# A change to a kernel

A Trainium2 kernel in raw Bass. Each change is traced through the code before it is run; then its result is given, and at the end why.

## The inputs

From the reference program:

~~~python
D_MODEL = 1024
BATCH = 1
SEQ = 128
DEPTH = 2
DEC_BATCH = 1
DEC_SEQ = 512
PAST_LEN = 128
GRID_W = 64
POOL_WINDOWS = (2, 4, 8, 16)
POOL_GROUP = 128
POOL_WIDTH = POOL_GROUP * len(POOL_WINDOWS)
N_HEADS = 8
QK_NOPE = 64
QK_ROPE = 32
QK_HEAD = QK_NOPE + QK_ROPE
V_HEAD = 64
Q_RANK = 384
KV_RANK = 256
ATTN_WIDTH = N_HEADS * V_HEAD
MIX_WIDTH = POOL_WIDTH + ATTN_WIDTH
IN_WIDTH = POOL_WIDTH + Q_RANK + KV_RANK + QK_ROPE
N_EXPERTS = 16
N_GROUPS = 4
EXPERTS_PER_GROUP = N_EXPERTS // N_GROUPS
TOP_K = 2
D_EXPERT = 256
ROPE_BASE = 10000.0
EPS = 1e-6
Q_BLOCK = 128
kernel_name = 'hybrid_pool_mla_moe_diffusion_step'
_drawn_inputs = setup_inputs
def setup_inputs(seed: int = 0) -> dict:
    key = jax.random.key(seed)
    ks = jax.random.split(key, 32)
    def nrm(k, shape, s):
        return jax.random.normal(k, shape, jnp.float32) * s
    def gain(k, shape):
        return 1.0 + 0.05 * jax.random.normal(k, shape, jnp.float32)
    return {
        'x_prompt': nrm(ks[0], (BATCH, SEQ, D_MODEL), 1.0),
        'x_sample': nrm(ks[1], (DEC_BATCH, DEC_SEQ, D_MODEL), 1.0),
        'cache_ckv': nrm(ks[2], (DEC_BATCH, DEPTH, PAST_LEN, KV_RANK), 1.0),
        'cache_krope': nrm(ks[3], (DEC_BATCH, DEPTH, PAST_LEN, QK_ROPE), 1.0),
        'c': nrm(ks[4], (DEC_BATCH, D_MODEL), 1.0),
        'c_ctx': nrm(ks[5], (D_MODEL,), 1.0),
        'ada_w': nrm(ks[6], (DEPTH, D_MODEL, 6 * D_MODEL), 0.5 * D_MODEL ** -0.5),
        'ada_b': nrm(ks[7], (DEPTH, 6 * D_MODEL), 0.02),
        'norm1_g': gain(ks[8], (DEPTH, D_MODEL)),
        'norm2_g': gain(ks[9], (DEPTH, D_MODEL)),
        'w_in': nrm(ks[10], (DEPTH, D_MODEL, IN_WIDTH), D_MODEL ** -0.5),
        'pool_w': nrm(ks[11], (DEPTH, len(POOL_WINDOWS), POOL_GROUP, POOL_GROUP), POOL_GROUP ** -0.5),
        'pool_scale': gain(ks[12], (DEPTH, POOL_WIDTH)),
        'q_a_norm_g': gain(ks[13], (DEPTH, Q_RANK)),
        'w_uq': nrm(ks[14], (DEPTH, Q_RANK, N_HEADS * QK_HEAD), Q_RANK ** -0.5),
        'kv_a_norm_g': gain(ks[15], (DEPTH, KV_RANK)),
        'w_ukv': nrm(ks[16], (DEPTH, KV_RANK, N_HEADS * (QK_NOPE + V_HEAD)), KV_RANK ** -0.5),
        'q_norm_g': gain(ks[17], (DEPTH, QK_HEAD)),
        'k_norm_g': gain(ks[18], (DEPTH, QK_HEAD)),
        'w_out': nrm(ks[19], (DEPTH, MIX_WIDTH, D_MODEL), MIX_WIDTH ** -0.5),
        'router_w': nrm(ks[20], (D_MODEL, N_EXPERTS), D_MODEL ** -0.5),
        'router_b': nrm(ks[21], (N_EXPERTS,), 0.01),
        'w_gate': nrm(ks[22], (DEPTH, N_EXPERTS, D_MODEL, D_EXPERT), D_MODEL ** -0.5),
        'w_up': nrm(ks[23], (DEPTH, N_EXPERTS, D_MODEL, D_EXPERT), D_MODEL ** -0.5),
        'w_down': nrm(ks[24], (DEPTH, N_EXPERTS, D_EXPERT, D_MODEL), D_EXPERT ** -0.5),
    }
def setup_inputs(seed=0):
    import zlib
    import numpy as np
    out = dict(_drawn_inputs(seed))
    spreads = {}
    factors = {'cache_ckv': 2.916,
     'cache_krope': 5.507,
     'q_a_norm_g': 6.488,
     'q_norm_g': 8.0,
     'k_norm_g': 8.0}
    for name, (base, spread) in spreads.items():
        noise = np.random.default_rng([zlib.crc32(name.encode()), seed]).standard_normal(out[name].shape)
        drawn = base * np.exp(spread * noise) if base else spread * noise
        out[name] = jnp.asarray(drawn.astype(out[name].dtype))
    for name, factor in factors.items():
        out[name] = (out[name] * factor).astype(out[name].dtype)
    return out
~~~

## The kernel

This version passes the check below. Parts that the changes do not touch are left out, as marked.

~~~python
from contextlib import ExitStack
import numpy as np
import concourse.bass as bass
from concourse import mybir
F32 = mybir.dt.float32
F16 = mybir.dt.float16
I32 = mybir.dt.int32
U32 = mybir.dt.uint32
ALU = mybir.AluOpType
ACT = mybir.ActivationFunctionType
AX = mybir.AxisListType
P = 128
DEPTH = 2
D = 1024
DC = D // P
SEQ, DEC = 128, 512
NT = (SEQ + DEC) // P
NTOK = NT * P
GRID_W = 64
WINDOWS = (2, 4, 8, 16)
NG = len(WINDOWS)
POOLW = NG * P
H = 8
NOPE, ROPE, VH = 64, 32, 64
QH = NOPE + ROPE
QR, KVR = 384, 256
QC, KC = QR // P, KVR // P
INW = POOLW + QR + KVR + ROPE
NE, EG, GE = 16, 4, 4
DE = 256
EPS = 1e-6
SCALE = 1.0 / float(np.sqrt(QH))
NKT = NT + 1
NLK = NKT - 1
CTX = NKT - 1
NPIECE = 6
HALF = 512
CH = 64
NSTEP = 18
# ... lines 40 to 46 stand in the diff
    UNITS += [(1 + 2 * (g_ % 2) + i, 2 * (g_ // 2) + hh, g_) for i in range(2) for hh in range(2)]
NU = len(UNITS)
LAST_OF = {UNITS[n][2]: n for n in range(NU)}
PV_AT = {LAST_OF[g_] + 3: g_ for g_ in range(-1, NGRP)}
GAP = 16
PW = GAP + SEQ + GAP + DEC + GAP
# ... lines 53 to 66 left out
def constants():
    cols, at = [], {}
# ... lines 69 to 71 left out
        at[name] = (sum(c.shape[1] for c in cols), a.shape[1])
# ... lines 73 to 95 left out
    def half(name, a):
# ... lines 97 to 101 left out
    half("row", np.tile(i[None, :], (P, 1)))
    half("step", np.tile(np.arange(NSTEP)[None], (P, 1)))
# ... lines 104 to 112 left out
def step_kernel(nc, x_prompt, x_sample, cache_ckv, cache_krope, c, c_ctx, ada_w, ada_b, norm1_g, norm2_g, w_in, pool_w,
# ... lines 114 to 116 left out
    with es:
# ... lines 118 to 123 left out
        big = sb("big", [P, 39552])
# ... lines 125 to 163 left out
        ident = k_("ident")
# ... lines 165 to 172 left out
        def at(lo, *shape):
            return view(big, lo, shape)
        crow = part_s[0:16, 0:P]
# ... lines 176 to 199 stand in the diff
        ckvT = [at(29440 + 256 * i, KC, P) for i in range(2)]
        cn = [at(29952 + 640 * i, QR + KVR) for i in range(2)]
        qn = at(31232, H, QH)
        kn = at(32000, H, QH)
        xn = [at(32768 + D * i, D) for i in range(2)]
# ... lines 205 to 208 left out
        rq = [at(36992 + 128 * i, H, 16) for i in range(4)]
# ... lines 210 to 216 stand in the diff
        probT = [flat[:, 0:2 * NLK * 2 * P].rearrange("p (a k n) -> p a k n", a=2, n=2 * P),
                 big[:, 34688:34688 + 2 * NLK * 2 * P].rearrange("p (a k n) -> p a k n", a=2, n=2 * P)]
        rwg = at(37248, DC * 2, NE).rearrange("p (k c) e -> p k c e", c=2)
        gate = at(37504, 2, D)
# ... lines 221 to 229 stand in the diff
        lgt = view(big, rt + 2750, (NT, NE))
        cmp8 = view(big, rt + 160, (NT * EG, GE, 2 * GE))
        wsel = view(big, rt + 800, (NT * EG, GE))
        rank = view(big, rt + 880, (NT * EG, GE))
# ... lines 234 to 242 left out
        nb = view(big, rt + 1670, (NE,))
        endb = view(big, rt + 1690, (NE,))
        startx = view(big, rt + 1710, (NE + 1,))
        ecmp = view(big, rt + 1730, (NCHUNK, NE))
# ... lines 247 to 252 stand in the diff
        oneb = big[:, rt + 3480:rt + 3480 + 2 * NT * NSTEP // 2].bitcast(F16).rearrange("p (j n) -> p j n", n=NSTEP)
        slot_a = big[:, rt + 3610:rt + 3620].bitcast(U32)
# ... lines 255 to 262 stand in the diff
        bank = [es.enter_context(nc.psum_tensor(f"bank{i}", [P, HALF], F32)) for i in range(4, 8)]
        pair = [es.enter_context(nc.psum_tensor(f"pair{i}", [P, 2 * HALF], F32)) for i in range(2)]
        tb4, tb5, o6, a7 = bank
        kv_bank = [o6, a7]
# ... lines 267 to 275 left out
        ld_win, ld_winp, ld_small, ld_uq, ld_ukv = (sem(n) for n in ("ld_win", "ld_winp", "ld_small", "ld_uq", "ld_ukv"))
# ... lines 277 to 280 left out
        ld_w = [sem(f"ld_w{s}") for s in range(RING)]
# ... lines 282 to 286 left out
        def lsem(name, count):
            per_layer[name] = (sem(name), count)
            return per_layer[name][0]
        dv, pl = sem("dve_chain"), sem("pool_chain")
        x_sq, x_rs, h_ready = lsem("x_sq", 3 * NT), lsem("x_rs", 2 * NT), lsem("h_ready", 2 * NT)
        t_mm, t_a, t_d = (lsem(n, NTURN) for n in ("t_mm", "t_a", "t_d"))
        xt_mm, xt_a, xt_d = lsem("xt_mm", 2 * NT), lsem("xt_a", NT + 1), lsem("xt_d", NT)
        r_nb, r_one, r_gate = lsem("r_nb", 1), lsem("r_one", 2), lsem("r_gate", 1)
        r_mm, r_l, r_e = lsem("r_mm", 3), lsem("r_l", 2), lsem("r_e", 2)
        col2_mm, col2_ev, rwg_s, off_mm, off_s = (lsem(n, c) for n, c in (
            ("col2_mm", 2), ("col2_ev", 2), ("rwg_s", 1), ("off_mm", 2), ("off_s", 2)))
        ld_gn2, ld_pw = sem("ld_gn2"), sem("ld_pw")
        h_st = [lsem("h_st0", 48), lsem("h_st1", 32)]
        in_mm, in_act, in_dve = (lsem(n, NT + NG) for n in ("in_mm", "in_act", "in_dve"))
        low_sq, low_r = (lsem(n, NT) for n in ("low_sq", "low_r"))
        q_mm, q_sq, q_ss, q_rs, q_n, q_rd = (lsem(n, NT) for n in ("q_mm", "q_sq", "q_ss", "q_rs", "q_n", "q_rd"))
        kv_mm, k_sq, k_ss, k_rs, v_cp, k_n, k_rd, krr_s = (lsem(n, NT + 1) for n in (
            "kv_mm", "k_sq", "k_ss", "k_rs", "v_cp", "k_n", "k_rd", "krr_s"))
        keep_s, keep_out, pool_z = lsem("keep_s", 1), lsem("keep_out", 16), lsem("pool_z", 1)
        pool_d, pool_mm, pool_ea, pool_ed = (lsem(n, NG) for n in ("pool_d", "pool_mm", "pool_ea", "pool_ed"))
        s_sc, s_mx, s_exp, s_nm, s_pt, s_pta, s_ptb = (lsem(n, NU) for n in (
# ... lines 308 to 315 stand in the diff
                    for l in range(DEPTH)]
        moe_in = [sem(f"g_in_{l}") for l in range(DEPTH)]
        def passed(s, l):
            return next((n for t, n in per_layer.values() if t is s), 0) * l
        ctx_of = lambda t: 0 if t == 0 else 1
        key_tile = lambda t: CTX if t == 0 else t
        KV_ORDER = [0] + [key_tile(t) for t in range(NT)]
# ... lines 323 to 325 left out
        def _(sp):
# ... lines 327 to 336 left out
            def ada_rows(gi, k):
                layer, g = GROUPS[gi]
# ... lines 339 to 345 stand in the diff
                    sp.dma_start(dst, src[l].rearrange("(a n) -> a n", a=1).broadcast_to([P, dst.shape[1]]))\
                      .then_inc(ld_small, 16)
                sp.dma_start(kr[:, 0, :], cache_krope[0, l]).then_inc(ld_small, 16)
                if l > 0:
# ... lines 350 to 359 stand in the diff
            sp.dma_start(crow[0:8], c_ctx.rearrange("(k p) -> k p", p=P)).then_inc(ld_cond, 16)
# ... lines 361 to 363 left out
            for k in range(DC):
# ... lines 365 to 369 left out
                sp.dma_start(first_w[k], ada_rows(0, k)).then_inc(ld_first[k // 2], 16)
# ... lines 371 to 373 left out
            for s in range(RING):
                sp.sem_inc(ld_w[s], 48)
            rest = y_rows[NSTEP_MIN * P:, :].rearrange("(t p) (a n) -> p t a n", p=P, n=P)
            sp.wait_ge(ld_cond, 16 * 3)
            for t in range(NSTEP - NSTEP_MIN):
                sp.dma_start(rest[:, t], ident.unsqueeze(1).broadcast_to([P, DC, P])).then_inc(y_fill, 16)
            for l in range(DEPTH):
# ... lines 381 to 391 left out
                def spread(dst, gi, lo, count):
                    for c2 in range(2):
                        row = mod_rows[gi, c2, lo:lo + D].rearrange("(a n) -> a n", a=1)
                        sp.dma_start(dst[:, c2, :], row.broadcast_to([P, D])).then_inc(count, 16)
                vw = lay[l]
                sp.wait_ge(t_mm, L(t_mm) + NTURN)
                if l == 0:
                    sp.wait_ge(ada_cs, 1)
                    sp.dma_start(gn1[:, :], norm1_g[1].rearrange("(k p) -> p k", p=P), allow_slow_non_contiguous=True)\
                      .then_inc(ld_gn1, 16)
                sp.dma_start(vw.pw[:, :, :], pool_w[l].rearrange("g p n -> p g n")).then_inc(ld_pw, 16)
                for n, gi in enumerate(LAYER_GROUPS[l]):
                    load_ada(gi, 0)
                    load_ada(gi, 1)
                    if n > 0:
# ... lines 407 to 410 left out
                sp.wait_ge(s_pv, L(s_pv) + 1)
                for h in range(2):
                    sp.dma_start(vw.wo[h][:, :, :], w_out[l, :, h * HALF:(h + 1) * HALF]
                                 .rearrange("(k p) n -> p k n", p=P)).then_inc(ld_wo[h], 16)
                sp.wait_ge(mod_st, 64 * l + 32)
                sp.wait_ge(c_x, NT * l)
                spread(gate, 3 * l + 1, 0, ld_gate)
                rows_out(LAYER_GROUPS[l][-1])
                sp.wait_ge(s_sc, L(s_sc) + NU)
                sp.wait_ge(mod_st, 64 * (l + 1))
                spread(vw.S, 3 * l + 1, D, ld_sg)
                spread(vw.G, 3 * l + 2, 0, ld_sg)
# ... lines 423 to 447 stand in the diff
                    load_expert(e)
                if l + 1 < DEPTH:
                    load_layer(l + 1, expert_done)
# ... lines 451 to 457 left out
        def _(pe):
            mm, tr = nc.tensor.matmul, nc.tensor.transpose
# ... lines 460 to 462 left out
            tr(a7[:, 0:16], crow, ident[0:16, 0:16]).then_inc(cond_t, 1)
# ... lines 464 to 496 left out
            for l in range(DEPTH):
                vw = lay[l]
                groups = LAYER_GROUPS[l]
                def turn(kind, n):
# ... lines 501 to 508 left out
                    elif kind == "low":
                        if n == 0:
                            pe.wait_ge(ld_small, (l + 1) * (6 * 16))
                            src = cache_n
                        else:
# ... lines 514 to 516 left out
                            src = cn[(n - 1) % 2][:, QR:QR + KVR]
# ... lines 518 to 650 left out
                def weigh(g):
                    pe.wait_ge(s_pta, L(s_pta) + LAST_OF[g] + 1)
                    pe.wait_ge(s_ptb, L(s_ptb) + LAST_OF[g] + 1)
                    if g < 0:
                        pe.wait_ge(k_sq, L(k_sq) + NT + 1)
                        pe.wait_ge(v_cp, L(v_cp) + NT + 1)
                        pe.wait_ge(k_rd, L(k_rd) + NT + 1)
                        for h in range(H):
                            m = mm(o6[VH * (h % 2):VH * (h % 2) + VH, (h // 2) * P:(h // 2 + 1) * P],
                                   vw.V[:, CTX, h * VH:(h + 1) * VH], vw.probT_c[:, h, :], start=True, stop=True,
                                   tile_position=(0, VH * (h % 2)), skip_group_check=True)
                        m.then_inc(s_pv, 1)
                        return
                    hp, half = divmod(g, 2)
                    if half == 0:
                        pe.wait_ge(s_oc, L(s_oc) + 1 + hp)
                    for kt in range(NLK):
                        for hh in range(2):
                            h = 2 * hp + hh
                            m = mm(o6[VH * hh:VH * hh + VH, half * 2 * P:(half + 1) * 2 * P], vw.V[:, kt, h * VH:(h + 1) * VH],
                                   probT[g % 2][:, hh, kt, :], start=(kt == 0), stop=(kt == NLK - 1),
                                   tile_position=(0, VH * hh), skip_group_check=True)
                    m.then_inc(s_pv, 1)
                def ada_columns2(i):
# ... lines 675 to 701 left out
                pe.wait_ge(pool_ea, L(pool_ea) + NG)
                pe.wait_ge(pool_ed, L(pool_ed) + NG)
                def turn_x(j):
                    n, t = divmod(j, NT)
                    pe.wait_ge(op_x, L(op_x) + j + 1)
# ... lines 707 to 718 left out
                def logits(t):
                    return o6[:, t * NE:(t + 1) * NE] if t < 3 else pair[1][:, (4 - t) * HALF:(4 - t) * HALF + NE]
                def route(t, ks):
                    if ks[0] == 0:
                        pe.wait_ge(rwg_s, L(rwg_s) + 1)
                    last = t if ks[-1] < 4 else NT + t
# ... lines 725 to 731 stand in the diff
                if l == 0:
# ... lines 733 to 739 left out
                for j in range(2 * NT):
# ... lines 741 to 750 left out
                    m.then_inc(op_mm, 1)
# ... lines 752 to 762 left out
                route(3, range(4, DC)).then_inc(r_mm, 1)
                turn_x(2 * NT - 1)
                route(4, range(4, DC)).then_inc(r_mm, 1)
                pe.wait_ge(r_mask, L(r_mask) + 1)
# ... lines 767 to 774 left out
                m.then_inc(r_tot, 1)
# ... lines 776 to 779 left out
                m.then_inc(r_pe1, 1)
                g_in = moe_in[l]
                b_t, b_ta, b_td, b_sil, b_act, b_at, b_atc, b_ya, b_yd, gate_mm, up_mm, dn_mm, b_st, *w_s = by_layer[l]
                def turn_rows(ks):
                    for k in ks:
                        m = tr(pair[0][:, k * P:(k + 1) * P], xg[:, k * P:(k + 1) * P], ident)
# ... lines 786 to 795 stand in the diff
                            for h in range(2):
                                m = mm(dst[CH * h:CH * h + CH, 0:DE], xgT[:, k, CH * h:CH * h + CH],
                                       weights(h, k * 2 * DE + lo, DE), start=(k == 0), stop=(k == DC - 1),
# ... lines 799 to 805 stand in the diff
                    pe.wait_ge(w_gd, n + 1)
                    gate_up(tb4, 0).then_inc(gate_mm, 1)
# ... lines 808 to 829 stand in the diff
                                       tile_position=(0, CH * h), skip_group_check=True)
                    m.then_inc(dn_mm, 1)
# ... lines 832 to 838 stand in the diff
                    step(i, False)
                step(n_more, True)
        @block.scalar
        def _(act):
# ... lines 843 to 846 left out
            f(condT[:, :, 0:2], a7[:, 0:16].rearrange("p (c k) -> p k c", k=DC), ACT.Silu).then_inc(cond_s, 1)
# ... lines 848 to 852 left out
            def scale_first(l, t):
                comb = lay[l].comb
                act.wait_ge(c_in[t], (l + 1) * 32)
                f(comb[2 * t], comb[2 * t], ACT.Copy, scale=gates2[:, t:t + 1]).then_inc(c_hi, 1)
            for l in range(DEPTH):
                vw = lay[l]
                def evac_h(t):
                    i = TURN_AT["h", t]
                    act.wait_ge(t_mm, L(t_mm) + i + 1)
                    cols, src = slice(t * P, (t + 1) * P), tb4[:, :].rearrange("p (k n) -> p k n", n=P)
# ... lines 863 to 879 left out
                def low_squares(t):
# ... lines 881 to 883 left out
                    src = in_bank(t)
                    f(sq_cq, src[:, 0:QR], ACT.Square, accum_out=low_ss[:, t, 0:1])
                    f(sq_ckv, src[:, HALF:HALF + KVR], ACT.Square, accum_out=low_ss[:, t, 1:2]).then_inc(low_sq, 1)
                    f(kr[:, key_tile(t), :], src[:, HALF + KVR:HALF + KVR + ROPE], ACT.Copy).then_inc(in_act, 1)
                def u_evac(n):
# ... lines 889 to 891 left out
                    f(vw.u[:, G_ORDER[n], LAT0:LAT0 + DEC], pair[0][:, 0:DEC], ACT.Copy).then_inc(in_act, 1)
# ... lines 893 to 900 left out
                def kv_read(j):
                    kt = KV_ORDER[j]
# ... lines 903 to 905 left out
                    f(sq_kr, kr[:, kt, :], ACT.Square, accum_out=kr_ss[:, kt:kt + 1])
                    for n in range(2):
                        m = f(sq_k[:, 4 * n:4 * n + 4, :],
                              kv_bank[n][:, :].rearrange("p (h d) -> p h d", d=P)[:, :, 0:NOPE], ACT.Square)
                    m.then_inc(k_sq, 1)
                    for n in range(2):
                        m = f(vw.V[:, kt, n * 256:(n + 1) * 256].rearrange("p (h d) -> p h d", d=VH),
                              kv_bank[n][:, :].rearrange("p (h d) -> p h d", d=P)[:, :, NOPE:P], ACT.Copy)
                    m.then_inc(v_cp, 1)
                if l == 0:
                    for t in range(NT):
# ... lines 917 to 1001 left out
                def evac_x(j):
# ... lines 1003 to 1009 stand in the diff
                    act.wait_ge(op_x, L(op_x) + j + 1)
# ... lines 1011 to 1013 left out
                def store_h2(t):
                    act.wait_ge(h_ready, L(h_ready) + NT + t + 1)
                    act.dma_start(h2_rows[t * P:(t + 1) * P, :], xn[t % 2]).then_inc(h_st[t % 2], 16)
# ... lines 1017 to 1035 left out
                def rows_copy(n):
                    act.wait_ge(b_t, n)
                    f(xgT[:, 0:4, :], pair[0][:, 0:HALF].rearrange("p (k n) -> p k n", n=P), ACT.Copy).then_inc(b_ta, 1)
# ... lines 1039 to 1057 stand in the diff
                        gu(0).then_inc(w_g, 1)
                        gu(1).then_inc(w_u, 1)
# ... lines 1060 to 1063 left out
                    f(yb[:, 0:HALF], pair[1][:, 0:HALF], ACT.Copy).then_inc(b_ya, 1)
                    act.wait_ge(b_ya, n + 2)
                    act.wait_ge(b_yd, n + 2)
# ... lines 1067 to 1075 stand in the diff
                n_more = act.value_load(n_more_s[0:1, 0:1], min_val=NSTEP_MIN - 1, max_val=NSTEP - 1)
                gu, down = half_weights(0)
# ... lines 1078 to 1083 stand in the diff
                act.wait_ge(b_st, n_more * 16 + 32)
                act.sem_inc(y_done, 1)
# ... lines 1086 to 1088 left out
        def _(pool):
            tt, ts = nc.gpsimd.tensor_tensor, nc.gpsimd.tensor_scalar
# ... lines 1091 to 1093 left out
            for l in range(DEPTH):
                vw = lay[l]
                def link(ins):
                    ins.then_inc(pl, 1)
                    chain[0] += 1
                    pool.wait_ge(pl, chain[0])
                def row_rs(j):
                    pool.wait_ge(x_sq, L(x_sq) + j + 1)
                    link(ts(ss[:, j:j + 1], ss[:, j:j + 1], 1.0 / D, EPS, ALU.mult, ALU.add))
                    tt(rs[:, j:j + 1], ss[:, j:j + 1], mhalf[:, 0:1], ALU.pow).then_inc(x_rs, 1)
# ... lines 1104 to 1108 left out
                def rope_key(j):
                    kt = KV_ORDER[j]
# ... lines 1111 to 1127 left out
                def head_rs_of(j, which):
                    s_ = head_ss[:, j % 2, which, :]
                    if which == 1:
                        kt = KV_ORDER[j]
# ... lines 1132 to 1134 left out
                def pool_group(g):
                    if g == G_ORDER[0]:
                        pool.wait_ge(pool_z, L(pool_z) + 1)
                    src, bufs = vw.u[:, g, :], (vw.pa, vw.pb)
                    link(tt(vw.pa[:, 1:PW], src[:, 0:PW - 1], src[:, 1:PW], ALU.add))
                    for lv in range(1, g + 1):
                        r, lo = 1 << (lv - 1), 1 << lv
# ... lines 1142 to 1226 left out
        def _(ve):
# ... lines 1228 to 1233 left out
            def link(ins):
                ins.then_inc(dv, 1)
                chain[0] += 1
                ve.wait_ge(dv, chain[0])
            def combine(l, t):
                comb = lay[l].comb
# ... lines 1240 to 1258 left out
            def columns_out(gi):
# ... lines 1260 to 1262 left out
                src = a7[:, 0:32].rearrange("p (k j c) -> p k j c", j=4, c=2)
# ... lines 1264 to 1271 left out
            for l in range(DEPTH):
                vw = lay[l]
                groups = LAYER_GROUPS[l]
                def norm(t):
# ... lines 1276 to 1278 left out
                    v.tensor_scalar(xn[t % 2], x[:, t, :], rs[:, t:t + 1], None, ALU.mult).then_inc(h_ready, 1)
                def norm2(t):
                    ve.wait_ge(x_rs, L(x_rs) + NT + t + 1)
                    if t >= 2:
                        ve.wait_ge(h_st[t % 2], L(h_st[t % 2]) + 16 * (t // 2))
# ... lines 1284 to 1286 left out
                    v.tensor_tensor(xn[t % 2], xn[t % 2], vw.S[:, c2, :], ALU.add).then_inc(h_ready, 1)
                def gain_half(n):
                    cols = slice(n * HALF, (n + 1) * HALF)
                    return v.tensor_tensor(xn[0][:, cols], x[:, NT - 1, cols], vw.G[:, 1, cols], ALU.mult)
                def evac_h(t):
                    ve.wait_ge(t_mm, L(t_mm) + TURN_AT["h", t] + 1)
                    cols, src = slice(t * P, (t + 1) * P), tb5[:, :].rearrange("p (k n) -> p k n", n=P)
                    c2 = ctx_of(t)
                    for k in range(4):
                        m = v.tensor_scalar(actT[:, 4 + k, cols], src[:, k, :], gcol[:, 4 + k, c2:c2 + 1],
                                            scol[:, 4 + k, c2:c2 + 1], ALU.mult, ALU.add)
                    m.then_inc(t_d, 1)
                def evac_x(j):
# ... lines 1300 to 1306 stand in the diff
                    ve.wait_ge(in_act, L(in_act) + t + 1)
# ... lines 1308 to 1311 left out
                    src, to = in_bank(t), cn[t % 2]
                    stt = v.scalar_tensor_tensor
# ... lines 1314 to 1363 left out
                def k_norm(j):
                    kt = KV_ORDER[j]
# ... lines 1366 to 1504 left out
                tt, ts, red, stt = v.tensor_tensor, v.tensor_scalar, v.tensor_reduce, v.scalar_tensor_tensor
                def scale_logits(t):
                    ve.wait_ge(r_mm, L(r_mm) + max(1, t - 1))
                    ve.wait_ge(x_rs, L(x_rs) + NT + t + 1)
                    src = o6[:, t * NE:(t + 1) * NE] if t < 3 else pair[1][:, (4 - t) * HALF:(4 - t) * HALF + NE]
# ... lines 1510 to 1536 left out
                for j in range(2 * NT):
                    n, t = divmod(j, NT)
# ... lines 1539 to 1552 stand in the diff
                        v.memset(startx[:, 0:1], 0.0)
                    if 6 <= j <= 8:
                        norm2(j - 6)
                    if j == 8:
# ... lines 1557 to 1562 left out
                        ve.wait_ge(h_st[0], L(h_st[0]) + 16 * 2)
                        link(gain_half(0))
                ve.wait_ge(op_x, L(op_x) + 2 * NT)
# ... lines 1566 to 1571 left out
                select(2, 3, NT).then_inc(r_mask, 1)
                ve.wait_ge(dv, after_gain)
                stt(xn[0], xn[0], rs[:, 2 * NT - 1:2 * NT], vw.S[:, 1, :], ALU.mult, ALU.add).then_inc(h_ready, 1)
# ... lines 1575 to 1599 left out
                v.tensor_copy(idx, pair[1][:, 0:NSTEP]).then_inc(r_idx, 1)
                link(ts(fin, ends, 1.0, None, ALU.add))
                link(ts(fin, fin, 1, None, ALU.logical_shift_right))
                ts(n_more_s, fin[:, NE - 1:NE], -1.0, None, ALU.add).then_inc(r_fin, 1)
# ... lines 1604 to 1616 left out
                ve.sem_inc(r_gate, 1)
                b_t, b_ta, b_td, b_sil, b_act, b_at, b_atc, b_ya, b_yd, gate_mm, up_mm, dn_mm, b_st, *w_s = by_layer[l]
                def rows_copy(n):
                    ve.wait_ge(b_t, n)
                    v.tensor_copy(xgT[:, 4:8, :], pair[0][:, HALF:2 * HALF].rearrange("p (k n) -> p k n", n=P)).then_inc(b_td, 1)
# ... lines 1622 to 1639 stand in the diff
                        gu(0).then_inc(w_g, 1)
                        gu(1).then_inc(w_u, 1)
                    ve.wait_ge(dn_mm, n + 1)
                    if not last:
                        down().then_inc(w_d, 1)
# ... lines 1645 to 1659 stand in the diff
            for t in range(NT):
# ... lines 1661 to 1665 left out
    table, at = constants()
# ... lines 1667 to 1679 left out
~~~

## The check

Each version is built for the chip and then run in the instruction-level simulator with its race detector on. The run must end, and the outputs must be finite and agree with the reference within bounds. A version can fail by a data race, a semaphore race, a deadlock, NaN or inf, wrong values, a read of memory that it has not written, or a refusal by the build. The simulator fills memory that was never written with NaN and refuses most reads of bytes that still belong to an earlier tile. The race detector takes semaphore waits and drains, with what follows from them, as order. Queue order serves between TensorE's matmuls and transposes, except in the row-tile case below; on another engine it does not order a compute instruction's write after an earlier compute instruction's read, whatever the distance. It also counts as data races, when nothing orders them, two engines on one PSUM bank and 32-partition quadrant, reads included; two matmuls from different row tiles of one tiling mode into one bank and quadrant; and two Pool instructions in which different Q7 cores both read or both write the same 16 partitions, the cores being counted from each operand's start partition. A wait on an engine's compute instruction covers its earlier compute instructions. Most reads of SBUF or PSUM bytes last written under another tensor's name are refused, padding included.

## Change 1, to the kernel above

~~~diff
--- before.py
+++ after.py
@@ -40,7 +40,7 @@
 NSTEP_MIN = 2 * NTOK // P
 NCHUNK = 2 * NSTEP
 NSLOT = NSTEP * P
-RING = 4
+RING = 5
 NGRP = H
 UNITS = [(0, h, -1) for h in range(H)]
 for g_ in range(NGRP):
@@ -176,24 +176,23 @@
         class Views:
             pass
         def layer_views(l):
-            a, b = 0, 14336
             vw = Views()
-            vw.win_q = at(a, DC, INW - POOLW)
-            vw.wukv = at(a + 5376, KC, H * (NOPE + VH))
-            vw.wuq = at(a + 7424, QC, H * QH)
-            vw.win_p = at(a + 9728, DC, POOLW)
-            vw.u = at(a, NG, PW)
-            vw.pa, vw.pb = at(a + NG * PW, PW), at(a + (NG + 1) * PW, PW)
-            vw.pw = at(a + 4128, NG, P)
-            vw.probT_c = at(a + 12320, H, P)
-            vw.wo = [at(a + 6144 + 4096 * n, DC, HALF) for n in range(2)]
-            vw.comb = [at(b + D * i, D) for i in range(2 * NT)]
-            vw.qT = at(b, H, NTOK)
-            vw.kT = at(b + 5120, H, NKT * P)
-            vw.V = at(b + 11264, NKT, H * VH)
-            vw.S, vw.G, vw.gain = at(b, 2, D), at(b + 2048, 2, D), at(b + 4096, D)
-            vw.out_s = [at(b + 5120 + HALF * i, HALF) for i in range(4)]
-            vw.xT = at(b + 7168, DC, NTOK)
+            vw.win_q = at(12288, DC, INW - POOLW)
+            vw.wukv = at(17664, KC, H * (NOPE + VH))
+            vw.wuq = at(19712, QC, H * QH)
+            vw.win_p = at(24576, DC, POOLW)
+            vw.u = at(12288, NG, PW)
+            vw.pa, vw.pb = at(12288 + NG * PW, PW), at(12288 + (NG + 1) * PW, PW)
+            vw.pw = at(16416, NG, P)
+            vw.wo = [at(16928, DC, HALF), at(24576, DC, HALF)]
+            vw.comb = [at(D * i, D) for i in range(2 * NT)]
+            vw.qT = at(0, H, NTOK)
+            vw.kT = at(6144, H, NKT * P)
+            vw.V = at(22016, NKT, H * VH)
+            vw.probT_c = at(5120, H, P)
+            vw.S, vw.G, vw.gain = at(0, 2, D), at(2048, 2, D), at(4096, D)
+            vw.out_s = [at(5120 + HALF * i, HALF) for i in range(2)]
+            vw.xT = [at(22016, 4, NTOK), at(18432, 4, NTOK)]
             return vw
         lay = [layer_views(l) for l in range(DEPTH)]
         cqT = [at(28672 + 384 * i, QC, P) for i in range(2)]
@@ -210,7 +209,7 @@
         sq_q, sq_k, sq_kr = at(37504, H, QH), at(38272, H, NOPE), at(38784, ROPE)
         sq_cq, sq_ckv = at(38816, QR), at(39200, KVR)
         rope_t = at(39456, 2, ROPE)
-        first_w = [at(14336 + 2048 * k, 4, HALF) for k in range(DC)]
+        first_w = [at(2048 * k if k < 6 else 28672 + 2048 * (k - 6), 4, HALF) for k in range(DC)]
         ada_ring = [at(28672 + 2048 * i, 4, HALF) for i in range(2)]
         prob = [at(32768 + 640 * i, NLK, P) for i in range(3)]
         flat = actT[:, :, :].rearrange("p a b -> p (a b)")
@@ -221,9 +220,17 @@
         wring = at(0, RING, 6144)
         wgu = [at(6144 * s, DC, 2 * DE) for s in range(RING)]
         wd = [at(6144 * s + 4096, 2, D) for s in range(RING)]
-        half_gu = at(24576, 4096)
-        half_d = at(29696, 2 * D)
+        half_gu = flat[:, 0:4096]
+        half_d = at(30720, 2 * D)
         fin = fin_s[:, :]
+        def fifths(n):
+            return (n * 13) >> 6
+        def slot_of(e):
+            return (e + 1) % RING
+        def loads_of(s, e):
+            return fifths(e + (RING + 1 - s if s > 0 else 1)) * 48
+        def loads_before(s, l):
+            return 48 + l * 48 * sum(slot_of(e) == s for e in range(NE))
         rt = 28672
         sel_s = view(big, rt, (NT * EG, GE))
         sig = view(big, rt + 80, (NT * EG, GE))
@@ -247,6 +254,7 @@
         idx = big[:, 35600:35600 + NSTEP].bitcast(U32)
         ech = big[:, 35620:35620 + NCHUNK].bitcast(I32)
         n_more_s = big[:, 35680:35681].bitcast(I32)
+        eslot = big[:, 35690:35690 + NCHUNK].bitcast(I32)
         slot_p = big[:, rt + 2690:rt + 2695].bitcast(F16)
         slot_q = big[:, rt + 2700:rt + 2705].bitcast(F16)
         onep = big[:, rt + 2840:rt + 3480].bitcast(F16).rearrange("p (j n) -> p j n", n=P)
@@ -255,8 +263,8 @@
         slot_b = big[:, rt + 3620:rt + 3630].bitcast(U32)
         prod = view(big, rt + 2520, (2, NT, NE))
         xg = xn[0]
-        xgT = at(28672, DC, P)
-        yb = at(31744, D)
+        xgT = flat[:, 4096:5120].rearrange("p (k n) -> p k n", n=P)
+        yb = xn[1]
         act_n = at(34816, DE)
         sil = at(35328, DE)
         acT = at(36992, 2, P)
@@ -308,8 +316,8 @@
             "s_sc", "s_mx", "s_exp", "s_nm", "s_pt", "s_pta", "s_ptb"))
         s_pv, s_oc = lsem("s_pv", 1 + NGRP), lsem("s_oc", 1 + NGRP // 2)
         op_mm, op_g, op_x = (lsem(n, 2 * NT) for n in ("op_mm", "op_g", "op_x"))
-        r_mask, r_tot, r_pe1, r_idx, r_ech, r_fin, y_done = (lsem(n, 1) for n in (
-            "r_mask", "r_tot", "r_pe1", "r_idx", "r_ech", "r_fin", "y_done"))
+        r_mask, r_tot, r_pe1, r_idx, r_ech, r_slot, r_fin, y_done = (lsem(n, 1) for n in (
+            "r_mask", "r_tot", "r_pe1", "r_idx", "r_ech", "r_slot", "r_fin", "y_done"))
         c_hi, c_x = lsem("c_hi", NT), lsem("c_x", NT)
         by_layer = [[sem(f"{n}{l}") for n in ("b_t", "b_ta", "b_td", "b_sil", "b_act", "b_at", "b_atc", "b_ya", "b_yd",
                                               "gate_mm", "up_mm", "dn_mm", "b_st", "w_ga", "w_gd", "w_ua", "w_ud", "w_da", "w_dd")]
@@ -339,7 +347,7 @@
                 return ada_w[layer, k * P:(k + 1) * P, 2048 * g:2048 * (g + 1)].rearrange("p (j n) -> p j n", n=HALF)
             def load_layer(l, expert_done):
                 vw = lay[l]
-                expert_done(12)
+                expert_done(11)
                 sp.dma_start(vw.win_q[:, :, :], w_in[l, :, POOLW:INW].rearrange("(k p) n -> p k n", p=P)).then_inc(ld_win, 16)
                 sp.dma_start(cache_n, cache_ckv[0, l]).then_inc(ld_small, 16)
                 for dst, src in ((gqa, q_a_norm_g), (gkva, kv_a_norm_g), (gq[:, :], q_norm_g), (gk[:, :], k_norm_g)):
@@ -350,10 +358,10 @@
                     sp.wait_ge(col2_ev, 2 * l)
                 sp.dma_start(gn2[:, :], norm2_g[l].rearrange("(k p) -> p k", p=P), allow_slow_non_contiguous=True)\
                   .then_inc(ld_gn2, 16)
-                expert_done(13)
+                expert_done(12)
                 sp.dma_start(vw.wukv[:, :, :], w_ukv[l].rearrange("(k p) n -> p k n", p=P)).then_inc(ld_ukv, 16)
                 sp.dma_start(vw.wuq[:, :, :], w_uq[l].rearrange("(k p) n -> p k n", p=P)).then_inc(ld_uq, 16)
-                expert_done(14)
+                expert_done(13)
                 sp.dma_start(vw.win_p[:, :, :], w_in[l, :, 0:POOLW].rearrange("(k p) n -> p k n", p=P)).then_inc(ld_winp, 16)
                 sp.dma_start(pscale[:, :], pool_scale[l].rearrange("(g p) -> p g", p=P),
                              allow_slow_non_contiguous=True).then_inc(ld_winp, 16)
@@ -423,25 +431,29 @@
                 sp.dma_start(vw.gain, norm2_g[l].rearrange("(a n) -> a n", a=1).broadcast_to([P, D])).then_inc(ld_sg, 16)
                 b_t, b_ta, b_td, b_sil, b_act, b_at, b_atc, b_ya, b_yd, gate_mm, up_mm, dn_mm, b_st, *w_s = by_layer[l]
                 def load_expert(e):
-                    s = e % RING
+                    s = slot_of(e)
                     sp.dma_start(wgu[s][:, :, 0:DE], w_gate[l, e].rearrange("(k p) n -> p k n", p=P)).then_inc(ld_w[s], 16)
                     sp.dma_start(wgu[s][:, :, DE:2 * DE], w_up[l, e].rearrange("(k p) n -> p k n", p=P)).then_inc(ld_w[s], 16)
                     sp.dma_start(wd[s][:, :, :], w_down[l, e].rearrange("(k p) n -> p k n", p=P)).then_inc(ld_w[s], 16)
                 def expert_done(e):
                     steps = sp.value_load(fin[0:1, e:e + 1], min_val=1, max_val=NSTEP)
                     sp.wait_ge(dn_mm, steps)
+                load_expert(0)
                 sp.wait_ge(pool_d, L(pool_d) + NG)
                 sp.wait_ge(pool_mm, L(pool_mm) + NG)
-                load_expert(0)
+                sp.wait_ge(op_mm, L(op_mm) + NT)
+                load_expert(1)
                 sp.wait_ge(op_g, L(op_g) + 2 * NT)
-                sp.wait_ge(op_mm, L(op_mm) + 2 * NT)
-                load_expert(1)
                 spread(gate, 3 * l + 2, D, ld_gate)
+                sp.wait_ge(r_mm, L(r_mm) + 3)
+                sp.wait_ge(h_st[0], L(h_st[0]) + 16 * 3)
+                load_expert(2)
                 sp.wait_ge(op_x, L(op_x) + 2 * NT)
-                sp.wait_ge(h_ready, L(h_ready) + 2 * NT)
-                load_expert(2)
-                sp.wait_ge(r_mm, L(r_mm) + 3)
+                sp.wait_ge(r_gate, L(r_gate) + 1)
+                sp.wait_ge(r_ech, L(r_ech) + 1)
+                sp.wait_ge(moe_in[l], 16)
                 load_expert(3)
+                load_expert(4)
                 sp.wait_ge(r_fin, L(r_fin) + 1)
                 for e in range(RING, NE):
                     expert_done(e - RING)
@@ -725,7 +737,7 @@
                     pe.wait_ge(xt_a, L(xt_a) + last // 2 + 1 + (last == 2 * NT - 1))
                     pe.wait_ge(xt_d, L(xt_d) + (last + 1) // 2)
                     for k in ks:
-                        m = mm(logits(t), vw.xT[:, k, t * P:(t + 1) * P], rwg[:, k, ctx_of(t), :], start=(k == 0),
+                        m = mm(logits(t), vw.xT[k // 4][:, k % 4, t * P:(t + 1) * P], rwg[:, k, ctx_of(t), :], start=(k == 0),
                                stop=(k == DC - 1))
                     return m
                 pe.wait_ge(rwg_s, L(rwg_s) + 1)
@@ -786,10 +798,11 @@
                     return m
                 def step(n, last):
                     first = pe.value_load(ech[0:1, bass.ds(n * 2, 1)], min_val=0, max_val=NE - 1)
+                    place = pe.value_load(eslot[0:1, bass.ds(n * 2, 1)], min_val=0, max_val=RING - 1)
                     w_ga, w_gd, w_ua, w_ud, w_da, w_dd = w_s
                     def weights(h, lo, cols):
                         if h == 0:
-                            return wring[:, bass.ds(first & (RING - 1), 1), lo:lo + cols].rearrange("p a n -> p (a n)")
+                            return wring[:, bass.ds(place, 1), lo:lo + cols].rearrange("p a n -> p (a n)")
                         return half_gu[:, lo:lo + cols] if lo < 4096 else half_d[:, lo - 4096:lo - 4096 + cols]
                     def gate_up(dst, lo):
                         for k in range(DC):
@@ -799,7 +812,7 @@
                                        tile_position=(0, CH * h), skip_group_check=True)
                         return m
                     for s in range(RING):
-                        pe.wait_ge(ld_w[s], ((first + (RING - s)) >> 2) * 48 + (192 * l + 48))
+                        pe.wait_ge(ld_w[s], loads_of(s, first) + loads_before(s, l))
                     pe.wait_ge(b_ta, n + 1)
                     pe.wait_ge(b_td, n + 1)
                     pe.wait_ge(w_ga, n + 1)
@@ -808,22 +821,26 @@
                     pe.wait_ge(w_ua, n + 1)
                     pe.wait_ge(w_ud, n + 1)
                     gate_up(tb5, DE).then_inc(up_mm, 1)
+                    def turn_act(k):
+                        pe.wait_ge(b_act, n * 2 + (k + 1))
+                        tr((o6, a7)[k][:, 0:P], act_n[:, k * P:(k + 1) * P], ident).then_inc(b_at, 1)
                     if not last:
                         pe.wait_ge(g_in, n * 16 + 32)
-                        turn_rows(range(5))
-                    pe.wait_ge(b_act, n + 1)
-                    for k in range(2):
-                        m = tr(o6[:, k * P:(k + 1) * P], act_n[:, k * P:(k + 1) * P], ident)
-                    m.then_inc(b_at, 1)
+                        turn_rows(range(3))
+                    turn_act(0)
+                    if not last:
+                        turn_rows(range(3, 5))
+                    turn_act(1)
                     if not last:
                         turn_rows(range(5, DC)).then_inc(b_t, 1)
                     pe.wait_ge(b_ya, n + 1)
                     pe.wait_ge(b_yd, n + 1)
-                    pe.wait_ge(b_atc, n + 1)
                     pe.wait_ge(w_da, n + 1)
                     pe.wait_ge(w_dd, n + 1)
                     for j in range(2):
                         for k in range(2):
+                            if j == 0:
+                                pe.wait_ge(b_atc, n * 2 + (k + 1))
                             for h in range(2):
                                 m = mm(pair[1][CH * h:CH * h + CH, j * HALF:(j + 1) * HALF], acT[:, k, CH * h:CH * h + CH],
                                        weights(h, 4096 + k * D + j * HALF, HALF), start=(k == 0), stop=(k == 1),
@@ -832,7 +849,7 @@
                 pe.wait_ge(r_gate, L(r_gate) + 1)
                 pe.wait_ge(g_in, 16)
                 turn_rows(range(DC)).then_inc(b_t, 1)
-                pe.wait_ge(r_ech, L(r_ech) + 1)
+                pe.wait_ge(r_slot, L(r_slot) + 1)
                 pe.wait_ge(r_fin, L(r_fin) + 1)
                 n_more = pe.value_load(n_more_s[0:1, 0:1], min_val=NSTEP_MIN - 1, max_val=NSTEP - 1)
                 with pe.Fori(0, n_more) as i:
@@ -1003,7 +1020,7 @@
                     n, t = divmod(j, NT)
                     act.wait_ge(xt_mm, L(xt_mm) + j + 1)
                     m = 2 if j == 2 * NT - 1 else 4
-                    f(vw.xT[:, 4 * n:4 * n + m, t * P:(t + 1) * P],
+                    f(vw.xT[n][:, 0:m, t * P:(t + 1) * P],
                       tb4[:, 0:m * P].rearrange("p (k n) -> p k n", n=P), ACT.Copy).then_inc(xt_a, 1)
                 def half_squares(j):
                     n, t = divmod(j, NT)
@@ -1039,19 +1056,21 @@
                 w_g, w_u, w_d = w_s[0::2]
                 def half_weights(n):
                     second = act.value_load(ech[0:1, bass.ds(n * 2 + 1, 1)], min_val=0, max_val=NE - 1)
-                    slot = wring[:, bass.ds(second & (RING - 1), 1), :].rearrange("p a n -> p (a n)")
+                    place = act.value_load(eslot[0:1, bass.ds(n * 2 + 1, 1)], min_val=0, max_val=RING - 1)
+                    slot = wring[:, bass.ds(place, 1), :].rearrange("p a n -> p (a n)")
                     mine = slice(0, 4)
                     def gu(part):
                         pieces = lambda q: q.rearrange("p (k c n) -> p k c n", c=2, n=DE)[:, mine, part, :]
                         return f(pieces(half_gu), pieces(slot[:, 0:4096]), ACT.Copy)
                     for s in range(RING):
-                        act.wait_ge(ld_w[s], ((second + (RING - s)) >> 2) * 48 + (192 * l + 48))
+                        act.wait_ge(ld_w[s], loads_of(s, second) + loads_before(s, l))
                     return gu, lambda: f(half_d[:, 0 * D:0 * D + D], slot[:, 4096 + 0 * D:4096 + 0 * D + D], ACT.Copy)
                 def step(n, last):
                     act.wait_ge(gate_mm, n + 1)
                     f(sil, tb4[:, 0:DE], ACT.Silu).then_inc(b_sil, 1)
-                    act.wait_ge(b_at, n + 1)
-                    f(acT[:, :, :], o6[:, 0:2 * P].rearrange("p (k n) -> p k n", n=P), ACT.Copy).then_inc(b_atc, 1)
+                    for k in range(2):
+                        act.wait_ge(b_at, n * 2 + (k + 1))
+                        f(acT[:, k, :], (o6, a7)[k][:, 0:P], ACT.Copy).then_inc(b_atc, 1)
                     if not last:
                         rows_copy(n + 2)
                         gu, down = half_weights(n + 1)
@@ -1067,9 +1086,8 @@
                     act.dma_start(y_rows[bass.ds(n * P, P), :], yb).then_inc(b_st, 16)
                 act.sem_inc(b_ya, 1)
                 act.sem_inc(b_st, 16)
-                rows_copy(1)
                 act.wait_ge(r_fin, L(r_fin) + 1)
-                act.wait_ge(r_ech, L(r_ech) + 1)
+                act.wait_ge(r_slot, L(r_slot) + 1)
                 act.wait_ge(r_gate, L(r_gate) + 1)
                 act.wait_ge(r_mm, L(r_mm) + 3)
                 act.wait_ge(y_fill, 16 * (NSTEP - NSTEP_MIN))
@@ -1078,6 +1096,7 @@
                 gu(0).then_inc(w_g, 1)
                 gu(1).then_inc(w_u, 1)
                 down().then_inc(w_d, 1)
+                rows_copy(1)
                 with act.Fori(0, n_more) as i:
                     step(i, False)
                 step(n_more, True)
@@ -1300,7 +1319,7 @@
                     n, t = divmod(j, NT)
                     ve.wait_ge(xt_mm, L(xt_mm) + j + 1)
                     m = 2 if j == 2 * NT - 1 else 0
-                    v.tensor_copy(vw.xT[:, 4 * n + m:4 * n + 4, t * P:(t + 1) * P],
+                    v.tensor_copy(vw.xT[n][:, m:4, t * P:(t + 1) * P],
                                   tb5[:, m * P:HALF].rearrange("p (k n) -> p k n", n=P)).then_inc(xt_d, 1)
                 def low_norm(t):
                     ve.wait_ge(low_r, L(low_r) + t + 1)
@@ -1539,14 +1558,14 @@
                     if j % 2 == 0 and j > 0:
                         evac_x(j - 1)
                     ve.wait_ge(op_mm, L(op_mm) + j + 1)
-                    if j >= 4:
-                        ve.wait_ge(op_x, L(op_x) + j - 3)
+                    if j >= 2:
+                        ve.wait_ge(op_x, L(op_x) + j - 1)
                     src = pair[(j % 4) // 2][:, (j % 2) * HALF:(j % 2 + 1) * HALF]
-                    v.tensor_tensor(vw.out_s[j % 4], src, gate[:, ctx_of(t), n * HALF:(n + 1) * HALF], ALU.mult)\
+                    v.tensor_tensor(vw.out_s[j % 2], src, gate[:, ctx_of(t), n * HALF:(n + 1) * HALF], ALU.mult)\
                         .then_inc(op_g, 1)
                     ve.wait_ge(op_g, L(op_g) + j + 1)
                     xs = x[:, t, n * HALF:(n + 1) * HALF]
-                    tt(xs, xs, vw.out_s[j % 4], ALU.add).then_inc(op_x, 1)
+                    tt(xs, xs, vw.out_s[j % 2], ALU.add).then_inc(op_x, 1)
                     if j == 0:
                         ve.wait_ge(off_mm, L(off_mm) + 2)
                         v.tensor_copy(off[:, :, :], a7[:, 2 * NE:4 * NE].rearrange("p (a b) -> p a b", b=NE)).then_inc(off_s, 1)
@@ -1622,18 +1641,21 @@
                 w_g, w_u, w_d = w_s[1::2]
                 def half_weights(n):
                     second = ve.value_load(ech[0:1, bass.ds(n * 2 + 1, 1)], min_val=0, max_val=NE - 1)
-                    slot = wring[:, bass.ds(second & (RING - 1), 1), :].rearrange("p a n -> p (a n)")
+                    place = ve.value_load(eslot[0:1, bass.ds(n * 2 + 1, 1)], min_val=0, max_val=RING - 1)
+                    slot = wring[:, bass.ds(place, 1), :].rearrange("p a n -> p (a n)")
                     mine = slice(4, 8)
                     def gu(part):
                         pieces = lambda q: q.rearrange("p (k c n) -> p k c n", c=2, n=DE)[:, mine, part, :]
                         return v.tensor_copy(pieces(half_gu), pieces(slot[:, 0:4096]))
                     for s in range(RING):
-                        ve.wait_ge(ld_w[s], ((second + (RING - s)) >> 2) * 48 + (192 * l + 48))
+                        ve.wait_ge(ld_w[s], loads_of(s, second) + loads_before(s, l))
                     return gu, lambda: v.tensor_copy(half_d[:, 1 * D:1 * D + D], slot[:, 4096 + 1 * D:4096 + 1 * D + D])
                 def step(n, last):
                     ve.wait_ge(b_sil, n + 1)
                     ve.wait_ge(up_mm, n + 1)
-                    v.tensor_tensor(act_n, sil, tb5[:, 0:DE], ALU.mult).then_inc(b_act, 1)
+                    for k in range(2):
+                        cols = slice(k * P, (k + 1) * P)
+                        v.tensor_tensor(act_n[:, cols], sil[:, cols], tb5[:, cols], ALU.mult).then_inc(b_act, 1)
                     if not last:
                         rows_copy(n + 2)
                         gu, down = half_weights(n + 1)
@@ -1645,15 +1667,20 @@
                     ve.wait_ge(b_st, n * 16 + 16)
                     v.tensor_copy(yb[:, HALF:D], pair[1][:, HALF:2 * HALF]).then_inc(b_yd, 1)
                 ve.sem_inc(b_yd, 1)
-                rows_copy(1)
                 ve.wait_ge(r_fin, L(r_fin) + 1)
                 ve.wait_ge(r_ech, L(r_ech) + 1)
                 ve.wait_ge(r_mm, L(r_mm) + 3)
+                link(ts(eslot, ech, 1.0, 13.0, ALU.add, ALU.mult))
+                link(ts(eslot, eslot, 6, None, ALU.logical_shift_right))
+                link(stt(eslot, eslot, -float(RING), ech, ALU.mult, ALU.add))
+                ts(eslot, eslot, 1.0, None, ALU.add).then_inc(r_slot, 1)
+                ve.wait_ge(r_slot, L(r_slot) + 1)
                 n_more = ve.value_load(n_more_s[0:1, 0:1], min_val=NSTEP_MIN - 1, max_val=NSTEP - 1)
                 gu, down = half_weights(0)
                 gu(0).then_inc(w_g, 1)
                 gu(1).then_inc(w_u, 1)
                 down().then_inc(w_d, 1)
+                rows_copy(1)
                 with ve.Fori(0, n_more) as i:
                     step(i, False)
                 step(n_more, True)
~~~

### Trace

1. Hunks in order.
- RING goes from 4 to 5.
- `layer_views`: weights move to 12288..28672, qT/comb to 0, probT_c to 5120, kT to 6144, V to 22016. xT is split in two and out_s drops to two buffers.
- `first_w`: six tiles at 0 and two at 28672.
- `half_gu` and `xgT` go into `flat`, `half_d` to 30720, `yb` to xn[1]. `fifths`, `slot_of`, `loads_of`, `loads_before` and `eslot` are new.
- `r_slot` is new. SP thresholds become 11, 12, 13, and expert loads 1 to 4 get new waits.
- PE: slot index from `eslot`, logits from the split xT, act transposes split over o6 and a7, `b_act`, `b_at` and `b_atc` at two per step.
- ACT and DVE: matching splits, `rows_copy(1)` later, `eslot` arithmetic.

2. Space in `big` (words). The ring is 5*6144 = 30720, `half_d` 30720..32768, xn 32768..34816, act_n to 35072, sil 35328..35584, idx 35600..35618, ech 35620..35656, n_more 35680, eslot 35690..35726, acT 36992..37248. These are disjoint. `flat` holds 8*640 = 5120: half_gu 0..4096, xgT 4096..5120.

3. Is the slot arithmetic right? `(n*13)>>6`: n=4 gives 0, 5 gives 1, 9 gives 117>>6 = 1, 10 gives 2, 14 gives 182>>6 = 2, 15 gives 3, 19 gives 247>>6 = 3, 20 gives 4. So it equals n//5 up to 20. For slot 1, `loads_of` uses e+5: e=0 gives 1, e=15 gives 4 (experts 0, 5, 10, 15). For slot 0 it uses e+1: e=3 gives 0, e=4 gives 1, e=14 gives 3. `loads_before` adds the initial 48 plus 4 or 3 loads per finished layer, and 4+3+3+3+3 = 16.

4. Does `eslot` agree? (e+1)*13, shifted by 6, then -5*q+e, then +1. e=0: 0, 0, 1. e=4: 65, 1, -1, then 0. e=9: 130, 2, -1, then 0. e=15: 208, 3, 0, then 1. All equal `(e+1)%5`. The values are small, so the fp32 ALU that the Trainium skill's VectorE page describes is exact. The -1 sits in an I32 view. Three `link` calls order the chain, the last instruction increments `r_slot`, and PE, ACT and DVE each wait on `r_slot` before `value_load`. DVE waits `r_ech` first, which covers the waits ACT and PE dropped.

5. Expert loads against old contents.
- e0, slot 1, 6144..12288: exactly kT. SP has passed `s_sc` + NU, so all score reads are over.
- e1, slot 2, 12288..18432: u, pa, pb, pw and the head of wo[0]. `pool_d`, `pool_mm` and `op_mm` + NT cover them, as j < NT is output half 0.
- e2, slot 3, 18432..24576: xT[1], the rest of wo[0], V tiles, xT[0]. `r_mm` + 3 ends the logits.
- e3, slot 4, 24576..30720: wo[1] ended by `op_x` + 2*NT; router scratch rt..rt+2048 by `r_gate` and `r_ech`.
- e4, slot 0, 0..6144: S, G, gain and out_s. `h_st[0]` at 48 follows the store of the last h2 tile, which follows DVE's final read of S. `op_x` covers out_s. The dropped `h_ready` wait is replaced this way.

6. Can SP deadlock? Its new waits are met by PE, DVE, ACT and Pool work preceding the first expert matmul, none of which needs experts 2 to 4. DVE's `ld_w` waits in `half_weights(0)` come after its own `r_gate` increment. No cycle shows.

7. Next-layer loads. win_q 12288..17664 lies in slot 2, last user expert 11. wukv and wuq end at 22016 in slots 2 and 3, last user 12. win_p 24576..28672 is in slot 4, last user 13. The thresholds match. comb 0..10240 is in slots 0 and 1, filled after y is done.

8. xT against wo. xT[1] at 18432 overlaps wo[0] up to 21024. `turn_x(5)` waits `op_x` 6, so six output matmuls, all of half 0 among them, are past. xT[0] ends at 24576 where wo[1] starts; it replaces V tiles whose reads precede the output projection.

9. out_s with two buffers: at j=2 the wait is `op_x` 1, the add of j=0; at j=9 it is 8, the add of j=7. Each frees its slot.

10. V against win_p. V[:, 5] (CTX) is 24576..25088, inside win_p. wo[1] over it is safe, because its load waits `s_pv` + 1, the context group. But `kv_read(1)` writes V[CTX], and the u matmuls read win_p. Must they be over? u goes through pair[0] and overwrites win_q, so u evacuation follows all five in-tiles. Evacuating tile 4 needs low turn 3, whose predecessor's evacuation needs only kv matmul 0 through ckvT[0]. So the printed buffers neither force nor forbid u before kv 1. The PE order is in the left-out lines 518 to 650, so this stays open. Before the change the two did not overlap.

11. Other layout overlaps. probT_c sits between qT (ends 5120) and kT. wo[0] starts at 16928, where pw ends. In layer 0, first_w and the weights are disjoint. first_w[6] and [7] are ada_ring's two buffers; the printed ring loads follow `t_mm` + NTURN, after the first columns were used.

12. `half_d` now covers rt+2048..rt+4096. ecmp reaches rt+2306 and onep rt+3480. ACT writes the lower half after `r_slot` (hence `r_ech` and `r_idx`) and `r_gate`. DVE writes the upper half after its `r_idx` copy, which followed the PE reads of onep. slot_a and slot_b there are not printed in use; the old yb covered them too. half_gu over actT comes after `r_mm` + 3, so after every output matmul.

13. Step loop, n=0: DVE gives `b_act` 1 and 2, PE waits 1 then 2, and ACT waits `b_at` 1 then 2 and gives `b_atc` 1 and 2, which PE awaits within j=0. n=1 uses 3 and 4; the last n uses 2n+1 and 2n+2. ACT reads o6 while PE writes a7, which are different banks. Next-step writes of o6 and a7 follow the `b_atc` waits. tb5, read twice, is rewritten after `b_act` 2n+2. act_n and sil are rewritten after `b_at` 2n+2. acT is rewritten after transposes that follow the down matmuls on PE, and matmuls complete in order.

14. xgT: `rows_copy(n+2)` waits `b_t`, which PE increments after gate and up of step n. The late `rows_copy(1)` blocks nothing in the preamble. yb in xn[1]: the h2 stores precede the gather, which precedes dn_mm.

15. Weighing: counts, slots and waits printed in the diff close. The riskiest new access is V[CTX] over win_p; no printed line closes it, though no printed line shows a failure. For the ring, the riskiest is expert 3 over router scratch, closed by the `r_gate` and `r_ech` waits. A pass is forecast; if it fails, a data race at V[CTX] is the likeliest form.

Verdict before the run: it passes the check (chance of passing: 68 in 100).

### Result

The version failed with a data race.

~~~text
RaceCondition: Single-core race (core 0)
WRITE(big) without proper synchronization with prior op WRITE(big) that updates ld_winp to 16, but this WRITE only waited on ld_winp >= 0. The prior op is SDMA packets on HWDGE queue of SP (qSPDynamicHW) engines 0,1,2,3,4,5,6,7,8,9,10,11,12,13,14,15 (#26 on engine 0).
Prior Instruction I-79 :  SP DMACopy out=[dt.float32@big_set+24576:[[39552, 128], [512, 8], [1, 512]]] in=[dt.float32@w_in_set:[[1184, 128], [151552, 8], [1, 512]]] queue=qSPDynamicHW mode=Copy oob_is_err=True cce_op=AluOpType.bypass single_packet=False ant_dge_precooked=True  update:S[ld_winp]+=16
Current Instruction I-4691 : ACT Activation out=[dt.float32@big_set+24576:[[39552, 128], [1, 256]]] in=[dt.float32@bank6_set+64:[[512, 128], [128, 4], [1, 64]], 0, 1, 0] func=ActivationFunctionType.Copy 
~~~

## Trying a fix

Step 10 named it: I-4691 is `kv_read(1)` copying bank6 into `V[:, CTX]` at 24576, where I-79 loads `win_p` and the wait counts `ld_winp` as 0. The context tile needs separate words. Moving it avoids a new wait whose order in left-out lines could deadlock.

~~~diff
--- before.py
+++ after.py
@@ -188,7 +188,8 @@
             vw.comb = [at(D * i, D) for i in range(2 * NT)]
             vw.qT = at(0, H, NTOK)
-            vw.kT = at(6144, H, NKT * P)
-            vw.V = at(22016, NKT, H * VH)
-            vw.probT_c = at(5120, H, P)
+            vw.kT = at(5120, H, NKT * P)
+            vw.V_c = at(11264, H * VH)
+            vw.V = at(22016, NLK, H * VH)
+            vw.probT_c = at(27648, H, P)
             vw.S, vw.G, vw.gain = at(0, 2, D), at(2048, 2, D), at(4096, D)
             vw.out_s = [at(5120 + HALF * i, HALF) for i in range(2)]
@@ -670,5 +671,5 @@
                         for h in range(H):
                             m = mm(o6[VH * (h % 2):VH * (h % 2) + VH, (h // 2) * P:(h // 2 + 1) * P],
-                                   vw.V[:, CTX, h * VH:(h + 1) * VH], vw.probT_c[:, h, :], start=True, stop=True,
+                                   vw.V_c[:, h * VH:(h + 1) * VH], vw.probT_c[:, h, :], start=True, stop=True,
                                    tile_position=(0, VH * (h % 2)), skip_group_check=True)
                         m.then_inc(s_pv, 1)
@@ -927,5 +928,5 @@
                     m.then_inc(k_sq, 1)
                     for n in range(2):
-                        m = f(vw.V[:, kt, n * 256:(n + 1) * 256].rearrange("p (h d) -> p h d", d=VH),
+                        m = f((vw.V_c if kt == CTX else vw.V[:, kt, :])[:, n * 256:(n + 1) * 256].rearrange("p (h d) -> p h d", d=VH),
                               kv_bank[n][:, :].rearrange("p (h d) -> p h d", d=P)[:, :, NOPE:P], ACT.Copy)
                     m.then_inc(v_cp, 1)
~~~

`V` now ends at 24576. `kT` ends at 11264 and `V_c` at 11776, so `kT` again meets `comb` and `out_s` as in the passing version. `probT_c` lies in `win_p` and `wo[1]` again, as it did there. Expert 0 waits for the score reads and SP has passed `s_pv`. The remaining risks are a left-out use of `vw.V` and a later fault, in layer 1 or the expert loop, hidden by this early one. Chance of passing: 77 in 100.

The patched version passed the check.

The new addresses remove the overlap, and the run shows no later fault in the simulator; it was not run on a chip. This is a cure by layout: no wait is added and the five-slot ring stays. `probT_c` gives up its separate place and again lies in `win_p`, where its order after the `u` matmuls rests on left-out lines.

## Why change 1 failed

Where a computed tile shares words with a loaded weight, either its write must be ordered after the load and after the weight's last read, or the load must be ordered after the tile's last use. The kernel before needed no such order between V and `win_p`: V stood at 25600..28672 and `win_p` at 9728..13824.

A chip can be harmed. The DMA page of the Trainium skill gives only the completion semaphore as order, so a late load can overwrite V, or V can corrupt weights still to be read (not run).

The trace in hindsight. Step 10 had the exact overlap but asked only whether the `u` matmuls are over, found that the buffers "neither force nor forbid" it, and left it open. Step 15 then weighed an unclosed overlap, created by this change, as a pass.

The load itself was never paired with the V write. No printed wait of ACT names `ld_winp`, and `load_layer` issues `win_p` after `win_q`, `wukv` and `wuq`, which suggests that the kv path can start before it. Those printed facts favoured a race, though they do not prove the order.

The sums of step 2 would have helped if carried on to the attention layout: `kT` and `qT` need 11264 words, so 512 words for the context tile fit below 12288 once `probT_c` leaves. Step 11's "In layer 0, first_w and the weights are disjoint" stands, as do the slot arithmetic of steps 3 and 4 and the semaphore counts of step 13. Step 8 has one wrong number, on which nothing turns: `xT[1]` ends at 20992, so its overlap with `wo[0]` ends there and not at 21024.

To carry over. When a re-layout puts a computed tile on bytes that a weight load fills, find the wait that orders the tile's first write after both the load and the weight's last reader, or the one that orders the load after the tile's last use. An overlap new to the change that no line closes should count as a likely race.
